# A change to a kernel

A Trainium2 kernel in Tile. Each change is traced through the code before it is run; then its result is given, and at the end why.

## The inputs

From the reference program:

~~~python
D_MODEL = 1024
BATCH = 1
SEQ = 1024
DEPTH = 1
N_META = 16
GLA_WIDTH = D_MODEL // 2
GLA_HEADS = 4
GLA_DV = GLA_WIDTH // GLA_HEADS
GLA_DK = GLA_DV // 2
GLA_QK = GLA_HEADS * GLA_DK
GATE_RANK = 16
GATE_NORM = 16.0
CHUNK = 64
SUB = 16
CONV_CH = D_MODEL - GLA_WIDTH
CONV_K = 3
D_FF = 4 * D_MODEL
EPS = 1e-6
PROJ_SIZES = (GLA_QK, GLA_QK, GLA_WIDTH, GLA_WIDTH, GATE_RANK, CONV_CH, CONV_CH, CONV_CH)
PROJ_WIDTH = 2 * GLA_QK + 2 * GLA_WIDTH + GATE_RANK + 3 * CONV_CH
_first_inputs = first_inputs
_narrow_inputs = first_inputs
HEAD_DIM = 64
W_FOX = (D_MODEL * 3 // 8) // HEAD_DIM * HEAD_DIM
N_HEADS_FOX = W_FOX // HEAD_DIM
CONV_CH_2 = D_MODEL // 4
W_DIL = D_MODEL - W_FOX - CONV_CH_2
N_HEADS_DIL = W_DIL // HEAD_DIM
DILATION_PAIRS = ((128, 1), (512, 4), (2048, 16))
CONV_K_2 = 31
FFN_CONV_K = 3
D_FF_2 = ((8 * D_MODEL // 3 + 127) // 128) * 128
Q_BLOCK = 128
OFF_QA = 0
OFF_KA = OFF_QA + W_FOX
OFF_VA = OFF_KA + W_FOX
OFF_FA = OFF_VA + W_FOX
def setup_inputs(seed=0):
    out = dict(first_inputs(seed))
    for name, value in second_inputs(seed + 1).items():
        if name != "x":
            out[name + "_2"] = value
    for name, value in third_inputs(seed + 2).items():
        if name != "x":
            out[name + "_3"] = value
    return out
def setup_inputs(seed=0):
    import zlib
    import numpy as np
    out = dict(_drawn_inputs(seed))
    spreads = {}
    factors = {'norm1_pre_3': 3.638, 'norm1_post_3': 3.91, 'b_pool_3': 3.636}
    for name, (base, spread) in spreads.items():
        noise = np.random.default_rng([zlib.crc32(name.encode()), seed]).standard_normal(out[name].shape)
        drawn = base * np.exp(spread * noise) if base else spread * noise
        out[name] = jnp.asarray(drawn.astype(out[name].dtype))
    for name, factor in factors.items():
        out[name] = (out[name] * factor).astype(out[name].dtype)
    return out
~~~

## The kernel

This version passes the check below. Parts that the changes do not touch are left out, as marked.

~~~python
from contextlib import ExitStack
import numpy as np
import concourse.bass as bass
import concourse.tile as tile
from concourse import mybir
F32 = mybir.dt.float32
F32R = mybir.dt.float32r
BF16 = mybir.dt.bfloat16
U8 = mybir.dt.uint8
AF = mybir.ActivationFunctionType
ALU = mybir.AluOpType
PSUM = bass.MemoryType.PSUM
DRAM = bass.MemoryType.DRAM
P = 128
D = 1024
T = 1024
KT = 8
NM = 16
EPS = 1e-6
NEG = -1e30
UW = 1056
HD = 64
VW = 130
SMALL = [
# ... lines 25 to 31 left out
SOFF = {}
# ... lines 33 to 36 left out
NS = _o
def _cols(w):
    k, n = w.shape
    return np.ascontiguousarray(w.reshape(k // P, P, n // P, P).transpose(2, 1, 0, 3))
def _pairs(w):
    n = w.shape[1]
    return np.ascontiguousarray(w.reshape(4, 2, P, n).transpose(0, 2, 1, 3))
def _feat(a):
    return np.ascontiguousarray(a.T.reshape(KT, P, a.shape[0]).transpose(1, 0, 2))
def lay_out(i):
# ... lines 47 to 53 left out
    w = i["w_in"][0]
    q, k, v, g, gr, cb, cc, cx = np.split(w, np.cumsum([256, 256, 512, 512, 16, 512, 512]), axis=1)
    a["w1_v"] = _pairs(np.concatenate([v, gr], 1))
    a["w1_qk"] = np.concatenate([_cols(k), _cols(q)])
    a["w1_g"] = _cols(g)
    a["w1_c"] = np.ascontiguousarray(
        np.stack([_cols(cc), _cols(cx), _cols(cb)], 1).reshape(12, P, KT, P))
    a["w1_gate"] = i["w_gate_up"][0]
    a["w1_out"] = _cols(i["w_out"][0])
# ... lines 63 to 96 left out
    def count(d):
        return sum(((d >= 0) & (d <= w) & (d % s == 0)).astype(np.float32)
                   for w, s in ((128, 1), (512, 4), (2048, 16)))
# ... lines 100 to 109 left out
    def __init__(self, ap, n, phase, kind="w", col=0):
        self.ap, self.n, self.phase, self.kind, self.col = ap, n, phase, kind, col
        self.hi = self.lo = self.raw = self.pool = self.grp = None
class Group:
    pass
class Stream:
    def __init__(self, k):
        self.k = k
        self.seq = []
        self.nd = self.ns = 0
        self.free = {"A": 4, "B": 0}
        self.pools = {}
        self.bphase = ()
        self.raws = []
        self.groom = [False, False]
    LEAD = 4.0
    def add(self, ap, n, phase, **kw):
        u = Unit(ap, n, phase, **kw)
        u.idx = len(self.seq)
        self.seq.append(u)
        return u
    def raw(self):
        p = self.raws.pop(0)
        self.raws.append(p)
        return p.tile([P, UW], F32, tag="raw", name="raw")
    def load(self):
        u = self.seq[self.nd]
        u.at = -100.0
        if u.ap is not None:
            u.raw = self.raw()
            self.k.nc.sync.dma_start(out=u.raw[:, :u.n], in_=u.ap)
            u.at = self.k.pe
        self.nd += 1
# ... lines 143 to 156 left out
    def _split(self):
# ... lines 158 to 172 left out
        else:
            self.free[u.pool] -= 1
            p = self.pools[u.pool]
            u.hi = p.tile([P, UW], F32R, tag="hi", name="whi")
            u.lo = p.tile([P, UW], F32R, tag="lo", name="wlo")
            src = u.raw
            L, R = slice(0, 512), slice(512, 1024)
# ... lines 180 to 198 left out
    def tick(self):
        self.k.ada_flush()
        if self.ns < self.nd and self.k.pe - self.seq[self.ns].at > self.LEAD:
            self._split()
    def get(self, u):
        while self.ns <= u.idx:
            if not self.k.ada_room():
                self.k.ada_flush(0)
            assert self._split(), "no slot"
        return u
    def done(self, u):
        self.free[u.pool] += 1
        u.hi = u.lo = None
HALVES = ((0, 512), (512, 1024))
class Kern:
    def __init__(self, tc, a, out):
        self.tc, self.nc, self.a, self.out = tc, tc.nc, a, out
        self.bgs = []
        self.due = {}
        self.pe = 0.0
        self.clk = {tc.nc.vector: 0.0, tc.nc.scalar: 0.0, tc.nc.gpsimd: 0.0}
        self.stacks = []
        self.ada_pend = []
        self.adap = None
    def col(self, name, j=0):
        o = SOFF[name] + j
        return self.sm[:, o:o + 1]
    def cols(self, name, n=8):
        return self.sm[:, SOFF[name]:SOFF[name] + n]
    def pool(self, name, bufs=1, space=None, side="left"):
        es = ExitStack()
        kw = {"side": side} if space is None else {"space": space}
        if space is PSUM:
            kw["side"] = side
        p = es.enter_context(self.tc.tile_pool(name=name, bufs=bufs, **kw))
        self.stacks.append(es)
        return p, es
    def count(self, eng, out, fixed, per):
        self.clk[eng] = max(self.clk[eng], self.pe) + fixed + per * out.free_size()
    def after(self, extra):
        return -max(max(self.clk.values()), self.pe) - extra
    def tt(self, out, a, b, op, eng=None):
        eng = eng or self.nc.vector
        eng.tensor_tensor(out=out, in0=a, in1=b, op=op)
        self.count(eng, out, 0.06, 1.05e-3 if eng is self.nc.vector else 2.3e-3)
    def stt(self, out, a, s, b, op0, op1):
        self.count(self.nc.vector, out, 0.06, 1.15e-3)
        self.nc.vector.scalar_tensor_tensor(out=out, in0=a, scalar=s, in1=b, op0=op0, op1=op1)
    def ts(self, out, a, s1, s2, op0, op1, eng=None):
        self.count(eng or self.nc.vector, out, 0.06, 0.6e-3 if eng is None else 1.2e-3)
        (eng or self.nc.vector).tensor_scalar(out=out, in0=a, scalar1=s1, scalar2=s2, op0=op0, op1=op1)
    def act(self, out, in_, f, bias=0.0, scale=1.0, **kw):
        self.count(self.nc.scalar, out, 0.1, 0.83e-3)
        if f == AF.Copy:
            self.nc.scalar.activation(out, in_, f, scale=scale, **kw)
        else:
            self.nc.scalar.activation(out, in_, f, bias=bias, scale=scale, **kw)
    def mm(self, out, l, r, s, e, grp=False):
        self.nc.tensor.matmul(out, l, r, start=s, stop=e, skip_group_check=grp)
        self.pe += r.free_size() * (4 if r.dtype == F32 else 1) / 2400.0
    def dma(self, out, in_):
        self.nc.sync.dma_start(out=out, in_=in_)
    def spill(self, dst, src):
        self.dma(dst, src.bitcast(F32))
    def load_r(self, dst, src):
        self.dma(dst.bitcast(F32), src)
    def split(self, hi, lo, src, eng=None):
        self.act(hi, src, AF.Copy)
        self.tt(lo, src, hi.bitcast(F32), ALU.subtract, eng)
    def ps(self):
        self.mmps.append(self.mmps.pop(0))
        return self.mmps[-1].tile([P, 512], F32, tag="mm", name="mm")
    def ax(self):
        while self.axps[0] in self.held:
            self.axps.append(self.axps.pop(0))
        self.axps.append(self.axps.pop(0))
        return self.axps[-1].tile([P, 512], F32, tag="ax", name="ax")
    def hold_now(self):
        assert sum(p not in self.held for p in self.axps) > 1
        t = self.ax()
        self.held[self.axps[-1]] = t
        return t
    def hold(self):
        while sum(p not in self.held for p in self.axps) < 2:
            yield 0.5
        return self.hold_now()
    def free(self, t):
        self.held = {p: x for p, x in self.held.items() if x is not t}
# ... lines 287 to 304 left out
    def bg(self, gen):
        self.bgs.append(gen)
        self.due[gen] = 0.0
        return gen
# ... lines 309 to 324 left out
    def step(self):
        self.fine(False)
    def wait(self, *gens):
        n = 0
        while any(g in self.bgs for g in gens) if gens else self.bgs:
            n += 1
            self.fine(False, gens if gens and n % 20 else list(self.bgs))
            if not gens:
                self.W.tick()
    def drain(self):
        self.wait()
    def mm3(self, ps, whi, wlo, xhi, xlo, first, last, grp=False):
        self.mm(ps, whi, xhi, first, False, grp)
        self.mm(ps, whi, xlo, False, False, grp)
        self.mm(ps, wlo, xhi, False, last, grp)
    def fm(self, u, ps, c0, c1, ks=range(KT), first=True, last=True):
        n = len(ks)
        for i, k in enumerate(ks):
            if i == 4:
                self.step()
            elif i % 2 == 0 and i:
                self.fine()
            w = slice(k * P, (k + 1) * P)
            self.mm3(ps, u.hi[:, w], u.lo[:, w], self.Hh[:, k, c0:c1], self.Hl[:, k, c0:c1],
                     first and i == 0, last and i == n - 1)
# ... lines 350 to 362 left out
    def feat(self, u, chunks, evac):
        self.W.get(u)
        for i, (c0, c1) in enumerate(chunks):
            ps = self.ps()[:, :c1 - c0]
            self.fm(u, ps, c0, c1)
            if i == len(chunks) - 1:
                self.W.done(u)
            evac(ps, c0, c1)
            self.W.tick()
            self.step()
            yield
    def run_(self, gen):
        for _ in gen:
            pass
    def rsqrt(self, v, p, n):
        s = self.smp.tile([P, 8], F32, tag="rs", name="rs")[:p, :n]
        r = self.smp.tile([P, 8], F32, tag="rr", name="rr")[:p, :n]
        t = self.smp.tile([P, 8], F32, tag="rt", name="rt")[:p, :n]
        self.act(s, v, AF.Sqrt)
        self.nc.vector.reciprocal(out=r, in_=s)
        self.tt(t, r, r, ALU.mult)
        self.tt(t, t, v, ALU.mult)
        self.ts(t, t, -0.5, 1.5, ALU.mult, ALU.add)
        self.tt(r, r, t, ALU.mult)
        return r
    def col_sums(self, ps, *srcs):
        for i in range(srcs[0].shape[-1] // P):
            for j, s in enumerate(srcs):
                self.mm(ps[:, i:i + 1], s[:, i * P:(i + 1) * P], self.ones[:, 0:1], j == 0,
                        j == len(srcs) - 1)
    def row_bcast(self, r, ps, nt=4, p=P, w=P):
        for i in range(nt):
            self.mm(ps[:, i * w:(i + 1) * w], r[:w, i:i + 1].to_broadcast([w, P]), self.ident[:w, :w],
                    True, True)
    def var_rstd(self, ps, nt, dim, p=P):
        v = self.smp.tile([P, 8], F32, tag="rv", name="rv")[:p, :nt]
        self.ts(v, ps, 1.0 / dim, EPS, ALU.mult, ALU.add)
        return self.rsqrt(v, p, nt)
    def rstd2(self, ps, nt):
        m2 = self.smp.tile([P, 4], F32, tag="m2", name="m2")[:, :nt]
        self.ts(m2, ps[:, 4:4 + nt], 1.0 / D, 0.0, ALU.mult, ALU.add)
        r1 = self.smp.tile([P, 4], F32, tag="r1", name="r1")[:, :nt]
        self.nc.vector.tensor_copy(r1, self.var_rstd(ps[:, :nt], nt, D))
        self.tt(m2, m2, r1, ALU.mult)
        self.tt(m2, m2, r1, ALU.mult)
        self.ts(m2, m2, 1.0, EPS, ALU.mult, ALU.add)
        r2 = self.rsqrt(m2, P, nt)
        self.tt(r2, r2, r1, ALU.mult)
        return r1, r2
    def acc(self):
        return self.ssp.tile([P, 1024], F32, tag="u", name="acc")
    def sq_add(self, acc, x, i, o=0, scale=1.0, eng=None):
        n = x.shape[-1]
        if i == 0 or i == KT - 1:
            d = o + 512 * (i > 0)
            self.act(acc[:, d:d + n], x, AF.Square, scale=scale)
        else:
            t = self.tp.tile([P, 512], F32, tag="t", name="sq")[:, :n]
            self.act(t, x, AF.Square, scale=scale)
            s = acc[:, o:o + n]
            self.tt(s, s, t, ALU.add, eng or self.nc.gpsimd)
    def acc_sums(self, ps, acc, o, n):
        self.col_sums(ps, acc[:, o:o + n], acc[:, 512 + o:512 + o + n])
    def norm_apply(self, part, rows, g, shift=None, keep=False):
        half, c0, c1 = part
        n, o = c1 - c0, c0 - half * 512
        pool = self.nc.gpsimd
        def rest(k, t):
            hi, lo = self.Hh[:, k, c0:c1], self.Hl[:, k, c0:c1]
# ... lines 432 to 445 left out
        for k in range(KT):
            x = self.X[half][:, k, o:o + n]
            t = x if keep else self.tp.tile([P, 512], F32, tag="t", name="nt")[:, :n]
# ... lines 449 to 454 left out
    def norm_gen(self, part, acc, g, shift=None, first=2.0, keep=False):
        half, c0, c1 = part
        n = c1 - c0
        yield self.after(first)
        ps = self.ax()
        self.acc_sums(ps, acc, c0 - half * 512, n)
        r = self.var_rstd(ps[:, :n // P], n // P, D)
        yield self.after(2.0)
        pb = yield from self.hold()
        self.row_bcast(r, pb, n // P)
        yield from self.norm_apply(part, pb[:, :n], g, shift, keep)
        self.free(pb)
# ... lines 467 to 483 left out
    def keep_x(self, half):
        c = half * 512
        for k in (0, 4):
            self.dma(self.xd[:, k:k + 4, c:c + 512], self.X[half][:, k:k + 4])
    def load_x(self, a=None):
        for half in (0, 1):
            c = half * 512
            for k in (0, 4):
                self.dma(self.X[half][:, k:k + 4], (self.xd if a is None else a)[:, k:k + 4, c:c + 512])
    def scale_x(self, half, g1, first=0.0):
        yield first
        pb = yield from self.hold()
        self.row_bcast(self.r1[half], pb)
        for k in range(KT):
            x = self.X[half][:, k]
            self.stt(x, x, g1[:, k:k + 1], pb, ALU.mult, ALU.mult)
            yield 1.0
        self.free(pb)
    def ada_room(self):
        return self.adap is not None and len(self.ada_pend) < 3
    def ada_unit(self, u):
        m = u.col
        acc = self.adap.tile([P, P], F32, tag="ada", name="ada")
        for k in range(KT):
            w = u.raw[:, k * P:(k + 1) * P]
            if k == 0:
                self.ts(acc, w, self.silc[:, 0:1], None, ALU.mult, ALU.bypass)
            else:
                self.stt(acc, w, self.silc[:, k:k + 1], acc, ALU.mult, ALU.add)
        self.ada_pend.append((m, acc, self.pe))
    def ada_flush(self, wait=8.0):
        while self.ada_pend and self.pe >= self.ada_pend[0][2] + wait:
            m, acc, _ = self.ada_pend.pop(0)
            ps = self.ax()
            self.mm(ps[:, 0:1], acc, self.ones[:, 0:1], True, True)
            self.tt(self.mod[:, m:m + 1], ps[:, 0:1], self.col("b_ada_3", m), ALU.add)
    CHUNKS = {"f1": [2, 2] + [4] * 7, "f2": [2] + [4] * 5, "f3": [2, 2] + [4] * 7}
    FIRST = {"f1": 8, "f2": 8, "f3": 12}
    PARTS = ((0, 0, 512), (1, 512, 768), (1, 768, 1024))
    def setup(self):
        nc = self.nc
        self.cst, _ = self.pool("cst")
        self.sm = self.cst.tile([P, NS], F32, name="smalls")
        self.ident = self.cst.tile([P, P], F32, name="ident")
        self.ones = self.cst.tile([P, P], F32, name="ones")
        self.mod = self.cst.tile([P, 48], F32, name="mod")
        self.silc = self.cst.tile([P, 8], F32, name="silc")
        for n in ("g12", "gA", "gg", "g2", "gp"):
            setattr(self, n, self.cst.tile([P, 8], F32, name=n))
        self.r1 = [self.cst.tile([P, 4], F32, name="r1_%d" % h) for h in (0, 1)]
# ... lines 534 to 539 left out
        self.Hh = self.Hp.tile([P, KT, T + NM], F32R, name="Hh")
        self.Hl = self.Hp.tile([P, KT, T + NM], F32R, name="Hl")
        self.drp, _ = self.pool("drp", 1, DRAM)
        self.mm2, _ = self.pool("mm2", 2, PSUM)
        self.ax2 = [self.pool("ax%d" % i, 1, PSUM)[0] for i in (0, 1)]
# ... lines 545 to 550 left out
        self.xd = self.drp.tile([P, KT, T], F32, name="xd")
        W, a = self.W, self.a
        S = self.S = {}
        def view3(n, ph, w, lo=0, hi=None):
            hi = a[w].shape[0] if hi is None else hi
            S.setdefault(n, []).extend(
                W.add(a[w][m].rearrange("p a b -> p (a b)"), a[w].shape[2] * a[w].shape[3], ph)
                for m in range(lo, hi))
        self.na = 0
        def ada(n):
            for _ in range(n):
                if self.na < 48:
                    W.add(a["w_ada"][self.na].rearrange("p a b -> p (a b)"), D, "ada", kind="ada",
                          col=self.na)
                    self.na += 1
        def ffn7(n, up, down, with_ada=0):
            U = a[up].shape[0] // 2
            S[n + "w"], S[n + "g"] = [], []
            def add(w, kind, g, n_=D):
                u = W.add(w, n_, n, kind=kind)
                u.grp = g
                return u
            def unit(m):
                return a[up][m].rearrange("p a b -> p (a b)")
            for g in range(self.FIRST[n]):
                S[n + "w"].append(W.add(unit(2 * g), D, n))
            for g in range(U):
                G = Group()
# ... lines 579 to 582 left out
            gd = S[n + "x"] = self.drp.tile([a[down].shape[0], P, T], F32, name="gd" + n)
# ... lines 584 to 611 left out
    def load_consts(self):
        self.dma(self.sm, self.a["smalls"])
        self.dma(self.ident, self.a["ident"])
    def open_x(self):
        xp, e1 = self.pool("xp", 1, None, "right")
        self.X = [xp.tile([P, KT, 512], F32, name="X%d" % h) for h in (0, 1)]
        self.tp, e2 = self.pool("tpx", 3, None, "right")
        self.x_es = [e2, e1]
        self.open_ss()
    def open_ss(self):
        self.ssp, e = self.pool("ssp", 2, None, "right")
        self.x_es.insert(0, e)
    def open_seven(self):
        self.close_ffn()
        self.x_es.pop(0).close()
        for i in (2, 3):
            p, e = self.pool("raw%d" % i, 1, None, "right")
            self.W.raws.insert(i - 2, p)
            self.x_es.insert(0, e)
        xp, self.ext_es = self.pool("ext", 1, None, "right")
        t2, t1, t4 = [xp.tile([P, 2, 4, 512], F32R, name=n) for n in ("t2", "t1", "t4")]
        self.t = [(t[:, 0], t[:, 1]) for t in (t1, t2, t4)]
    def drop_raws(self):
        self.W.raws = [p for p in self.W.raws if p.name in ("raw0", "raw1")]
    def close_x(self):
        for e in self.x_es:
            e.close()
    def open_ring(self, *phases, ada=False):
        self.W.pools["B"], e = self.pool("ringB", 2, None, "right")
        self.W.free["B"] = 2
        self.W.bphase = phases
        self.ffn_es = [e]
        if ada:
            self.adap, e = self.pool("adap", 3, None, "right")
            self.ffn_es.insert(0, e)
    def close_ffn(self):
        assert self.W.free["B"] == 2
        if self.adap:
            self.ada_flush(0)
            self.adap = None
        self.W.bphase = ()
        self.W.free["B"] = 0
        for e in self.ffn_es:
            e.close()
    def proj(self, us, evac, tail, ks=range(KT), cut=0, need=None, limit=2):
        W = self.W
# ... lines 658 to 692 left out
    def ready(self, part):
        self.wait(*(self.norms[c // 256] for c in range(part[1], part[2], 256)))
        while self.posted is not None and part[0] and len(self.posted) < 4:
            self.fine(False, [self.norms[3]])
# ... lines 697 to 717 left out
    def part7(self, u, o, piece, ps, first, last=True):
        for i in range(4):
            if i == 2:
                self.fine()
            w = slice(o + i * P, o + i * P + P)
            self.mm3(ps, u.hi[:, w], u.lo[:, w], piece[0][:, i], piece[1][:, i],
                     first and i == 0, last and i == 3, not first)
        self.W.tick()
        self.step()
    def up7(self, name):
# ... lines 728 to 730 left out
        M = len(first)
        W.groom = [False, False]
        sd = self.drp.tile([M, P, 512], F32, name="sd" + name)
        cd = self.drp.tile([M, P, 512], F32, name="cd" + name) if gated else None
        H = {(j, t): (Hh[:, 4 * j:4 * j + 4, 512 * t:512 * t + 512],
                      Hl[:, 4 * j:4 * j + 4, 512 * t:512 * t + 512]) for j in (0, 1) for t in (0, 1)}
        def relu2(dst, src, m, t, scale=1.0):
            self.act(dst, src, AF.Relu, scale=scale)
            self.act(dst, dst, AF.Square)
            nc.scalar.dma_start(out=gd[m, :, 512 * t:512 * t + 512], in_=dst)
        def conv(y, c, j):
            w = [self.col("ffn_conv_w_2", k * 44 + j) for k in range(3)]
            self.act(y, c, AF.Identity, bias=self.col("ffn_conv_b_2", j), scale=w[2])
            for k in (1, 2):
                self.stt(y[:, k:], c[:, :T - k], w[2 - k], y[:, k:], ALU.mult, ALU.add)
        def scratch():
            return self.tp.tile([P, 512], F32, tag="t", name="st")
# ... lines 748 to 773 left out
        def slot():
            n[0] += 1
            return X1[:, (n[0] - 1) % 8]
        def wide():
            n[0] += 1
            k = (n[0] - 1) % 8
            return self.X[k // 4][:, k % 4 * 2:k % 4 * 2 + 2].rearrange("p a b -> p (a b)")
        def start(g):
            ca = wide() if gated else None
            s1 = None
            if g < M:
                s1 = scratch() if gated else slot()
                nc.gpsimd.dma_start(out=s1, in_=sd[g])
                if gated:
                    nc.gpsimd.dma_start(out=ca[:, :512], in_=cd[g])
            return s1, ca
        if name == "f1":
            self.load_half(0)
        nxt = start(0)
        for g, G in enumerate(groups):
# ... lines 794 to 796 left out
            if gated:
                cb = wide()
                v, w, c22, c21 = ca[:, 512:], cb[:, :512], cb[:, 512:], cb[:, :512]
            else:
                v, w = slot(), slot()
# ... lines 802 to 832 left out
            if gated:
                yb = wide()
                conv(yb, cb, 22 + g)
            else:
                relu2(c21, c21, 2 * g + 1, 0)
# ... lines 838 to 854 left out
    def load_half(self, half):
        c = half * 512
        for k in (0, 4):
            self.nc.gpsimd.dma_start(out=self.X[half][:, k:k + 4], in_=self.xd[:, k:k + 4, c:c + 512])
    def down7(self, name, add, tail, quarters=False):
        W = self.W
# ... lines 861 to 916 left out
        def add(m, part, ps, first, last):
            half, c0, c1 = part
            o = c0 - half * 512
            x = self.X[half][:, m, o:o + c1 - c0]
            self.tt(x, x, ps, ALU.add)
            if last:
                if m == 0 and o == 0:
                    a1.append(self.acc())
                    a2.append(self.acc())
                self.sq_add(a1[half], x, m, o)
                self.sq_add(a2[half], x, m, o, g[:, m:m + 1], self.nc.vector)
        return add
    def logsig(self, out, z, e):
        self.stt(e, z, -1.0, z, ALU.mult, ALU.min)
        self.act(e, e, AF.Exp)
        self.act(e, e, AF.Ln, bias=1.0)
        self.stt(out, z, 0.0, e, ALU.min, ALU.subtract)
    def in_norm(self, xin, xs, c0, n):
        nt, p = (n // P, P) if n >= P else (1, n)
        c = slice(c0, c0 + n)
        ss, t = [xs.tile([P, 4, 256], F32, tag="xs", name="xs")[:, :, :n] for _ in range(2)]
# ... lines 938 to 950 left out
        for g in (0, 4):
            t = xs.tile([P, 4, 256], F32, tag="xs", name="xt")[:, :, :n]
# ... lines 953 to 959 left out
    def block1(self):
# ... lines 961 to 964 left out
        V = gp.tile([P, 9, 512], F32, name="V")
        q = gp.tile([P, 2, T], F32, name="q")
        kk = gp.tile([P, 2, T + NM], F32, name="kk")
        b = gp.tile([P, 2, T + NM], F32, name="b")
        dec = gp.tile([P, 2, 17], F32, name="dec")
        lvl = gp.tile([P, 7, P], U8, name="lvl")
        g0, g0_es = self.pool("gate0", 1, None, "right")
        wg = g0.tile([NM, 256], F32, name="wg")
        grt = g0.tile([P, 9, NM], F32, name="grt")
        xp, x_es = self.pool("xin", 1, None, "right")
        xin = xp.tile([P, KT, T + NM], F32, name="xin")
        xs, xs_es = self.pool("xs", 4, None, "right")
        chunks = [(0, 128), (128, 128), (256, 256), (512, 256), (768, 256), (T, NM)]
        def load(c0, n):
            if n < P:
                self.dma(xin[:, :, T:], a["mT"])
            else:
                for k in (0, 4):
                    self.dma(xin[:, k:k + 4, c0:c0 + n], a["xT"][:, k:k + 4, c0:c0 + n])
        load(*chunks[0])
        self.load_consts()
# ... lines 986 to 999 left out
        def norms():
            for c in range(2, 6):
                for _ in range(3 if c == 2 else 7):
                    yield
                next(norm[c])
                yield
                next(norm[c])
                ready[0] += 1
                if c < 5:
                    next(norm[c + 1])
# ... lines 1010 to 1014 left out
        next(norm[2])
        self.dma(wg, a["w1_gate"])
        for t in range(9):
            t0, n = t * P, (P if t < 8 else NM)
# ... lines 1019 to 1034 left out
        sg = sgp.tile([P, 4, T], F32, name="sg")
        g1, g1_es = self.pool("gate", 1, None, "right")
        def gates():
            lf = g1.tile([P, 7, P], F32, name="lf")
            self.dma(lf, a["lvl"])
            grT = g1.tile([NM, T + NM], F32, name="grT")
            zt = g1.tile([P, 2, T + NM], F32, name="zt")
            et = g1.tile([P, 2, T + NM], F32, name="et")
            mk = g1.tile([P, T + NM], F32, name="mk")
            nc.gpsimd.memset(mk, 1.0)
            nc.gpsimd.memset(mk[:, :T].rearrange("p (a b) -> p a b", b=64)[:, :, 0:1], 0.0)
            nc.gpsimd.memset(mk[:, T:T + 1], 0.0)
            for g in range(3):
                pt = self.ax()
# ... lines 1049 to 1092 left out
        yd = [self.drp.tile([3, P, T], F32, name="yc%d" % i) for i in range(2)]
        for m in range(4):
            cct = cp.tile([P, T + NM], F32, tag="cc", name="cct")
            yt = cp.tile([P, T], F32, tag="yt", name="yt")
# ... lines 1097 to 1107 left out
            def ev(ps, c0, c1):
# ... lines 1109 to 1119 left out
                hi = cp.tile([P, 512], F32R, tag="sh", name="sh")
                lo = cp.tile([P, 512], F32R, tag="sl", name="sl")
# ... lines 1122 to 1142 left out
    def gla(self, V, q, kk, b, sg, dec, lvl):
        nc = self.nc
        gw = self.gw
        kd = gw.tile([P, 2, NM], F32, tag="kdm", name="kdm", bufs=1)
# ... lines 1147 to 1154 left out
        kdT = gw.tile([NM, 256], F32, tag="kdTm", name="kdTm", bufs=1)
# ... lines 1156 to 1161 left out
        hs = gw.tile([P, 2, P], F32, tag="hs", name="hs", bufs=5)
# ... lines 1163 to 1166 left out
        def half4(ap, m):
            v = ap.rearrange("p a (n s m) -> p a n s m", s=2, m=m)
            return v[:, :, :, 0, :], v[:, :, :, 1, :]
        def elem(gi, m):
            sl = slice(gi * 256, gi * 256 + 256)
            f = gw.tile([P, 2, 256], F32, tag="f", name="f", bufs=3)
# ... lines 1173 to 1176 left out
            r = bl[:, :, :, m - 1:m].to_broadcast([P, 2, 128 // m, m])
            self.tt(fl, r, bl, ALU.subtract, nc.gpsimd)
            self.tt(fr, br, r, ALU.subtract, nc.gpsimd)
            self.act(f, f, AF.Exp)
            self.tt(fl, fl, kl, ALU.mult)
# ... lines 1182 to 1185 left out
        def ahead():
            if todo and len(fs) < 2:
                fs.append(elem(*todo.pop(0)))
        def norm(po, vs, so, gi):
            for par in range(2):
                sq = self.tp.tile([P, 512], F32, tag="t", name="sq")
# ... lines 1192 to 1205 left out
        for gi in range(4):
# ... lines 1207 to 1209 left out
            for par in range(2):
                t = gw.tile([P, 2, 2, P], F32, tag="A", name="At")
                nc.gpsimd.memset(t, 0.0)
                At.append(t)
            def pairs(l, lh, rh):
                pa = [self.ap_.tile([P, 2, 2, P], F32, tag="pa", name="pa") for _ in range(2)]
# ... lines 1216 to 1226 left out
            qe = gw.tile([P, 2, 256], F32, tag="qe", name="qe", bufs=1)
            ke = gw.tile([P, 2, 256], F32, tag="ke", name="ke", bufs=1)
# ... lines 1229 to 1231 left out
            k64 = ke.rearrange("p a (n c) -> p a n c", c=64)
            self.tt(k64, b64[:, :, :, 63:64].to_broadcast([P, 2, 4, 64]), b64, ALU.subtract, nc.gpsimd)
            self.act(ke, ke, AF.Exp)
            self.tt(ke, ke, kg, ALU.mult)
# ... lines 1236 to 1241 left out
            for i in range(2):
# ... lines 1243 to 1245 left out
                kT = gw.tile([P, 256], F32, tag="kT", name="kT", bufs=1)
# ... lines 1247 to 1251 left out
                for c in range(2):
# ... lines 1253 to 1258 left out
                    hn = gw.tile([P, 2, P], F32, tag="hs", name="hs", bufs=5)
# ... lines 1260 to 1268 left out
                f = fs.pop(0)
                pairs(l, f, f)
                ahead()
                yield
                yield
            vs = self.ax()
            po = [self.ap_.tile([P, 2, 2, P], F32, tag="pa", name="po") for _ in range(2)]
            for p in range(2):
                for i in range(2):
                    for par in range(2):
                        h = 2 * p + par
                        self.mm(po[par][:, p, i], V[:, 2 * gi + i, h * P:(h + 1) * P], At[par][:, p, i],
                                p == 0 and i == 0, False)
            for p in range(2):
                for i in range(2):
                    for c in range(2):
                        w = slice(i * P + c * 64, i * P + c * 64 + 64)
                        for par in range(2):
                            o = 64 * par
                            self.mm(po[par][:, p, i, c * 64:c * 64 + 64], st[2 * i + c][o:o + 64, p],
                                    qe[o:o + 64, p, w], False, p + i + c == 3)
            sv = sg.rearrange("p (a b) t -> p b a t", b=2)
            self.bg(norm(po, vs, [sv[:, par, :, sl] for par in range(2)], gi))
            yield
    def block2(self):
        nc, W, S, a = self.nc, self.W, self.S, self.a
        v = nc.vector
        dr = self.drp
        qd = [dr.tile([6, P, T], F32, name="qd%d" % i) for i in range(4)]
        vd = [dr.tile([6, P, 8, P], F32, name="vd%d" % i) for i in range(2)]
        augA = dr.tile([6, 6, T], F32, name="augA")
        augB = dr.tile([6, 4, T], F32, name="augB")
        yd = [dr.tile([2, P, T], F32, name="yd%d" % i) for i in range(2)]
        yf = dr.tile([3, P, T], F32, name="yf")
        self.flex(mm=2, ax=2)
        if self.ffn_es:
            self.close_ffn()
        self.tp, tp_es = self.pool("tp2", 2)
        stp, stp_es = self.pool("stg")
        vst = stp.tile([P, 6, P], F32R, name="vst")
        zf = stp.tile([P, 8, 6], F32, name="zf")
        cp, cp_es = self.pool("cv2")
        yc = [cp.tile([P, 30 + T], F32, name="yc%d" % m) for m in range(2)]
        ca = [cp.tile([P, T], F32, name="ca%d" % m) for m in range(2)]
        cb = cp.tile([P, T], F32, name="cb")
        def hilo():
            return [stp.tile([P, 512], F32R, tag=n, name=n) for n in ("qh", "ql")]
        NP = 12
        def conv():
            for m in range(2):
                while done[0] <= m:
                    yield
                w = [self.col("conv_w_2", t * 2 + m) for t in range(31)]
                def mul(t, o):
                    self.act(o, yc[m][:, t:t + T], AF.Copy, scale=w[t])
                self.ts(ca[m], yc[m][:, 0:T], w[0], self.col("conv_b_2", m), ALU.mult, ALU.add)
                mul(1, cb)
                todo = list(range(2, 1 + NP))
                nd = 30 - NP
                for i, t in enumerate(range(1 + NP, 31)):
                    self.stt(ca[m], yc[m][:, t:t + T], w[t], ca[m], ALU.mult, ALU.add)
                    if todo and (NP - 1 - len(todo)) * nd <= i * (NP - 1):
                        s = cp.tile([P, T], F32, tag="s", name="cs", bufs=2)
                        mul(todo.pop(0), s)
                        self.tt(cb, cb, s, ALU.add, nc.gpsimd)
                    if i % 3:
                        yield
                assert not todo
                yield
                self.tt(ca[m], ca[m], cb, ALU.add)
            for _ in range(5):
                yield
            for c0, c1 in self.CH2:
                pm = self.ax()
                for m in range(2):
                    self.mm(pm, self.ones, ca[m][:, c0:c1], m == 0, m == 1)
                mu = self.tp.tile([P, 512], F32, tag="t", name="mu")
                self.act(mu, pm, AF.Copy, scale=1.0 / 256)
                ss = cp.tile([P, T], F32, tag="s", name="css", bufs=2)
                for m in range(2):
                    x = ca[m][:, c0:c1]
                    self.tt(x, x, mu, ALU.subtract)
                    self.act(ss[:, m * 512:m * 512 + 512], x, AF.Square)
                yield
                yield
                ps = self.ax()
                self.col_sums(ps, ss[:, 0:512], ss[:, 512:T])
                r = self.var_rstd(ps[:, :4], 4, 256)
                yield
                yield
                pb = self.ax()
                self.row_bcast(r, pb)
                for m in range(2):
                    x = ca[m][:, c0:c1]
                    self.stt(x, x, self.col("cnorm_g_2", m), pb, ALU.mult, ALU.mult)
                    self.act(x, x, AF.Silu, bias=self.col("cnorm_b_2", m))
                    hi, lo = hilo()
                    self.split(hi, lo, x)
                    self.spill(yd[0][m, :, c0:c1], hi)
                    self.spill(yd[1][m, :, c0:c1], lo)
                yield
        done = [0]
        self.bg(conv())
        for m in range(2):
            v.memset(yc[m][:, 0:30], 0.0)
        for half, (c0, c1) in enumerate(self.CH2):
            for j in range(4):
                u, m = W.get(S["g2"][j]), j // 2
                ps = self.ps()
                self.fm(u, ps, c0, c1)
                if half:
                    W.done(u)
# ... lines 1381 to 1383 left out
                else:
                    t = self.tp.tile([P, 512], F32, tag="t", name="sgm")
# ... lines 1386 to 1411 left out
        def qk(u, i, scale, dst):
            def ev(ps, c0, c1):
                hi, lo = hilo()
                self.act(hi, ps, AF.Copy, scale=scale)
                self.stt(lo, ps, scale, hi.bitcast(F32), ALU.mult, ALU.subtract)
                self.spill(qd[dst][i, :, c0:c1], hi)
                self.spill(qd[dst + 1][i, :, c0:c1], lo)
            yield from self.feat(u, self.CH2, ev)
        def pair(i):
            yield from qk(S["qk2"][2 * i], i, 0.125, 0)
            yield from qk(S["qk2"][2 * i + 1], i, 1.0, 2)
        fp, fp_es = self.pool("fgt")
        def forget():
            zr = fp.tile([6, T], F32, name="zr")
            zs = fp.tile([6, T], F32, name="zs")
            bf = fp.tile([6, 1], F32, name="bf")
            on = fp.tile([6, T], F32R, name="on6")
            cr = fp.tile([6, T], F32, name="cr")
            h = [fp.tile([6, T], F32R, name=n) for n in ("ch", "cl", "nh", "nl")]
            self.dma(bf, a["b_forget"])
            v.memset(on.bitcast(F32), 1.0)
            yield
# ... lines 1434 to 1464 left out
        def dense():
            yield from values(S["vb2"], 384, 1)
            for i in (3, 4, 5):
                yield from pair(i)
        tb, tb_es = self.pool("tbl")
        identb = tb.tile([P, P], BF16, name="identb")
        v.tensor_copy(identb, self.ident)
        fox = tb.tile([P, 2, P], BF16, name="fox")
        dil = tb.tile([P, 3, T], BF16, name="dil")
        yp, yp_es = self.pool("yp")
        t = self.tp.tile([P, 512], F32, tag="t", name="tf")[:, 0:256].rearrange("p (a b) -> p a b", b=P)
        self.dma(t, a["fox"])
        v.tensor_copy(fox, t)
        t = yp.tile([P, 3, T], F32, tag="yT", name="tf")
        self.dma(t, a["dil"])
        for j in range(3):
            self.act(dil[:, j], t[:, j], AF.Copy)
# ... lines 1482 to 1485 left out
        def fox_in():
            for c0, c1 in self.CH2:
                for f in range(3):
                    t = self.tp.tile([P, 512], F32, tag="t", name="fi")
                    self.dma(t, yf[f, :, c0:c1])
                    yield 6.0
                    self.split(self.Hh[:, f, c0:c1], self.Hl[:, f, c0:c1], t)
# ... lines 1493 to 1526 left out
        def tail(part):
            half = part[0]
            if half == 0:
                self.ada_flush(0)
                self.ts(self.gA, self.mod[:, 8:16], 1.0, 1.0, ALU.mult, ALU.add)
                self.tt(self.gA, self.gA, self.cols("norm1_pre_3"), ALU.mult)
                self.tt(self.g12, self.gA, g, ALU.mult)
            return self.norm2_gen(part, a1[half], a2[half], self.g12, self.mod[:, 0:8], g)
        self.down7("f2", self.add_ffn(a1, a2, g), tail)
    def wait_branch(self, half):
        while half not in self.branches or self.branches[half] in self.bgs:
            self.fine(False, list(self.bgs))
    def attention(self, at):
        nc = self.nc
        sk, ep, yp = at["sk"], at["ep"], at["yp"]
        LAG = 4
        def load(h):
            br, hh = divmod(h, 6)
            pr, o = (h // 2), 64 * (h % 2)
            A1 = sk.tile([P, T], F32R, tag="A1", name="A1")
            A2 = sk.tile([70, T], F32R, tag="A2", name="A2")
            B1 = sk.tile([P, T], F32R, tag="B1", name="B1")
            B2 = sk.tile([70, T], F32R, tag="B2", name="B2")
            qh, ql, kh, kl = (t[pr, o:o + 64] for t in at["qd"])
            self.load_r(B1[0:64], qh)
            self.load_r(B1[64:128], qh)
            self.load_r(A1[0:64], kh)
            self.load_r(A1[64:128], kl)
            self.load_r(A2[0:64], kh)
            self.load_r(B2[0:64], ql)
            if br == 0:
                self.load_r(A2[64:70], at["augA"][hh])
                self.load_r(B2[64:68], at["augB"][hh])
            else:
                self.load_r(A2[64:66], at["augA"][0, 0:2])
            return dict(h=h, br=br, A1=A1, A2=A2, B1=B1, B2=B2)
        V = [sk.tile([P, 8, VW], F32R, name="V%d" % i, bufs=1) for i in (0, 1)]
        for t in V:
            nc.vector.memset(t[:, :, 128:VW].bitcast(F32), 1.0)
        def load_v(c):
            c["V"] = V[c["h"] % 2]
            self.load_r(c["V"][:, :, 0:P], at["vd"][c["br"]][c["h"] % 6])
        def scores(c, j):
            if j < 4:
                qt, c0, n = j, 0, (j + 1) * P
            else:
                qt, ch = 4 + (j - 4) // 2, (j - 4) % 2
                c0, n = (0, 512) if ch == 0 else (512, (qt - 3) * P)
            br = c["br"]
            kq = 68 if br == 0 else 64
            ps = self.ax()[:, :n]
            qs, ks = slice(qt * P, qt * P + P), slice(c0, c0 + n)
            self.mm(ps, c["B1"][:, qs], c["A1"][:, ks], True, False)
            diag = c0 + n == (qt + 1) * P
            self.mm(ps, c["B2"][:kq, qs], c["A2"][:kq, ks], False, br == 0 and not diag)
            if br == 1:
                o = 896 - qt * P + c0
                self.mm(ps, at["identb"], at["dil"][:, 0, o:o + n], False, True)
            elif diag:
                self.mm(ps[:, n - P:], at["identb"], at["fox"][:, 0], False, True)
            if j == 0:
                c["mx"] = ep.tile([P, 16], F32, tag="mx", name="mx")
            col = qt if c0 == 0 else 8 + qt
            nc.vector.tensor_reduce(out=c["mx"][:, col:col + 1], in_=ps, axis=mybir.AxisListType.X,
                                    op=ALU.max)
            if j == 11:
                mx = c["mx"]
                self.tt(mx[:, 4:8], mx[:, 4:8], mx[:, 12:16], ALU.max)
        def maxima(c):
            mx = c["mx"]
            pt = self.ax()
            nc.tensor.transpose(pt[:8, :P], mx[:, 0:8], self.ident)
            mh = ep.tile([8, P], F32R, tag="mh", name="mh")
            ml = ep.tile([8, P], F32R, tag="ml", name="ml")
            self.act(mh, pt[:8, :P], AF.Copy, scale=-1.0)
            self.stt(ml, pt[:8, :P], -1.0, mh.bitcast(F32), ALU.mult, ALU.subtract)
            o = 68 if c["br"] == 0 else 64
            for r, t in ((0, mh), (1, ml)):
                self.dma(c["B2"][o + r:o + r + 1, :].rearrange("o (a b) -> o a b", b=P).bitcast(F32),
                         t.bitcast(F32))
        ST = []
        for kt in range(8):
            if kt < 4:
                ST += [(kt, kt * P, 512 - kt * P), (kt, 512, 512)]
            else:
                ST.append((kt, kt * P, T - kt * P))
        def probs(c, j):
            kt, q0, n = ST[j]
            br = c["br"]
            kq = 70 if br == 0 else 66
            ps = self.ax()[:, :n]
            ks, qs = slice(kt * P, kt * P + P), slice(q0, q0 + n)
            diag = q0 == kt * P
            self.mm(ps, c["A1"][:, ks], c["B1"][:, qs], True, False)
            self.mm(ps, c["A2"][:kq, ks], c["B2"][:kq, qs], False, br == 0 and not diag)
            o = q0 - kt * P
            if br == 1:
                self.mm(ps, at["identb"], at["dil"][:, 1, o:o + n], False, True)
            elif diag:
                self.mm(ps[:, :P], at["identb"], at["fox"][:, 1], False, True)
            e = ep.tile([P, 512], F32, tag="e", name="e", bufs=3)[:, :n]
            self.act(e, ps, AF.Exp)
            if br == 1:
                self.tt(e, e, at["dil"][:, 2, o:o + n], ALU.mult)
            c["e"].append(e)
        def probs2(c, j):
            n = ST[j][2]
            e = c["e"].pop(0)
            ph = ep.tile([P, 512], F32R, tag="ph", name="ph", bufs=LAG)[:, :n]
            pl = ep.tile([P, 512], F32R, tag="pl", name="pl", bufs=LAG)[:, :n]
            self.split(ph, pl, e)
            c["p"].append((ph, pl))
        def pv(c, j):
            kt, q0, n = ST[j]
            ph, pl = c["p"].pop(0)
            if j == 0:
                c["O"] = [self.op_.tile([P, 512], F32, tag="o%d" % i, name="o%d" % i) for i in (0, 1)]
            half = q0 // 512
            o = c["O"][half][:, q0 % 512:q0 % 512 + n]
            v = c["V"]
            self.mm(o[0:66], v[:, kt, 64:VW], ph, kt == 0, False)
            self.mm(o[0:64], v[:, kt, 0:64], ph, False, False)
            self.mm(o[0:66], v[:, kt, 64:VW], pl, False, kt == 4 * half + 3)
        def finish(c, half):
            br, hh = divmod(c["h"], 6)
            if hh == 0 and half == 0:
                if br:
                    self.wait_branch(0)
                    self.wait_branch(1)
                    self.branches = {}
                    self.fox_done = True
                self.yT = yp.tile([P, 3, T], F32, tag="yT", name="yT")
            o = c["O"][half]
            y = self.yT
            p = hh % 2 * 64
            r = 64 * (1 - half) + p // 2
            self.act(rows[r:r + 1], o[64:65], AF.Copy)
            self.act(y[p:p + 64, hh // 2, half * 512:half * 512 + 512], o[0:64], AF.Copy)
            if p:
                self.bg(divide(y, br, hh // 2, half))
        def divide(y, br, t, half):
            yield self.after(0.5)
            ps = self.ax()
            b = 64 * (1 - half)
            for i in range(4):
                self.mm(ps[:, 2 * i:2 * i + 2], rows[b:b + 33, i * P:(i + 1) * P],
                        self.ident[b:b + 33, b:b + 33:32], True, True)
            r = yp.tile([P, 4, 2], F32, tag="rd", name="rd", bufs=2)
            nc.vector.reciprocal(out=r.rearrange("p a b -> p (a b)"), in_=ps[:, 0:8])
            rb = self.tp.tile([P, 512], F32, tag="t", name="rb")
            nc.vector.tensor_copy(rb.rearrange("p (a b) -> p a b", b=64),
                                  r.rearrange("p a (b o) -> p (a b) o", o=1).to_broadcast([P, 8, 64]))
# ... lines 1679 to 1687 left out
        def branch(br, y, half):
            c = slice(half * 512, half * 512 + 512)
            s = self.tp.tile([P, 512], F32, tag="t", name="bs")
            self.act(s, y[:, 0, c], AF.Square)
            for f in (1, 2):
                t = self.tp.tile([P, 512], F32, tag="t", name="bt")
# ... lines 1694 to 1702 left out
            for f in range(3):
# ... lines 1704 to 1707 left out
                else:
                    self.dma(at["yf"][f, :, c], x)
        rows = yp.tile([P, 512], F32, name="rows")
        nc.vector.memset(rows, 0.0)
# ... lines 1712 to 1756 left out
    def block3(self):
        nc, W, S, a = self.nc, self.W, self.S, self.a
        v, gp = nc.vector, nc.gpsimd
        self.flex(mm=2, ax=2)
        if self.ffn_es:
# ... lines 1762 to 1764 left out
        vg = bp.tile([P, 8, 512], F32, name="vg")
        ws = bp.tile([P, 4, P], F32, name="ws")
        tril = bp.tile([P, P], F32, name="tril")
        bsp = bp.tile([P, 4, P], F32, name="bsp")
        lnv = bp.tile([P, 2, 512], F32, name="lnv")
        mv = bp.tile([P, 8, 2], F32, name="mv")
        s6 = bp.tile([P, 8, 6], F32, name="s6")
        vrs = bp.tile([P, 8], F32, name="vrs")
        def consts():
            self.dma(ws, a["wsp"])
            self.dma(tril, a["tril"])
            self.dma(bsp.rearrange("p a b -> p (a b)"), a["bsp"].partition_broadcast(P))
            for j in range(2):
                self.dma(lnv[:, j], a["lnv"][j:j + 1].partition_broadcast(P))
            for h in range(4):
                self.tt(ws[:, h], ws[:, h], tril, ALU.mult, gp)
            self.tt(self.gg, self.mod[:, 16:24], self.cols("norm1_post_3"), ALU.mult, gp)
            self.ts(self.g2, self.mod[:, 32:40], 1.0, 1.0, ALU.mult, ALU.add, gp)
            self.tt(self.g2, self.g2, self.cols("norm2_pre_3"), ALU.mult, gp)
            self.tt(self.gp, self.mod[:, 40:48], self.cols("norm2_post_3"), ALU.mult, gp)
        def norm_v(g):
            c = slice(4 * g, 4 * g + 4)
            vr = self.smp.tile([P, 8], F32, tag="rv", name="vr")[:, :4]
            self.ts(vr, mv[:, c, 1], 1.0, EPS, ALU.mult, ALU.add)
            v.tensor_copy(vrs[:, c], self.rsqrt(vr, P, 4))
            for t in range(4 * g, 4 * g + 4):
                yield
                x = vg[:, t]
                self.ts(x, x, mv[:, t, 0:1], vrs[:, t:t + 1], ALU.subtract, ALU.mult)
                self.tt(x, x, lnv[:, 0], ALU.mult, gp)
                yield
                self.tt(x, x, lnv[:, 1], ALU.add)
# ... lines 1797 to 1816 left out
        u_ = bu.tile([P, 4, T], F32, name="u_")
        zp, zp_es = self.pool("zb", 1, None, "right")
        zb = zp.tile([P, 4, T], F32, name="zb")
        wab = [zp.tile([P, T], F32, name="w%d" % i) for i in (0, 1)]
        wpl = zp.tile([P, 4, P], F32, name="wpl")
        rcn = zp.tile([P, 4, 16], F32, name="rcn")
        self.dma(wpl, a["w_pool"])
        self.dma(rcn, a["rcnt"])
        def pools():
            for g in range(4):
# ... lines 1827 to 1847 left out
        def spatial():
            for h in range(4):
                for g, (c0, c1) in enumerate(self.CH2):
# ... lines 1851 to 1856 left out
                    t = self.tp.tile([P, 512], F32, tag="t", name="sgt")
# ... lines 1858 to 1874 left out
        def ev(ps, c0, c1):
            self.act(u_[:, j, c0:c1], ps, AF.Gelu_apprx_tanh)
            if j == 3:
                self.wait(pl)
                for k in (4, 5, 6, 7, 0, 1, 2):
                    src = zb[:, k - 4, c0:c1] if k > 3 else u_[:, k, c0:c1]
                    self.split(self.Hh[:, k, c0:c1], self.Hl[:, k, c0:c1], src, gp if k % 2 else None)
            ready[1] += 1
# ... lines 1883 to 1888 left out
        def need(half):
            while ready[2] <= half:
                self.fine(False, list(self.bgs))
        def evac(m, part, ps, i):
            half, c0, c1 = part
            o = c0 - half * 512
            if not M:
# ... lines 1896 to 1902 left out
                M.extend(self.hp.tile([P, KT, 512], F32, tag="h%d" % h, name="M%d" % h) for h in (0, 1))
# ... lines 1904 to 1959 left out
        def take_slots():
            ts = []
            for q in "AB":
                while W.free[q] and len(ts) < 8:
                    W.free[q] -= 1
                    for n in ("hi", "lo"):
                        t = W.pools[q].tile([P, UW], F32R, tag=n, name="xr").bitcast(F32)[:, :T]
                        t = t.rearrange("p (a b) -> p a b", b=512)
                        k = len(ts)
                        self.dma(t, self.xd[:, k:k + 2, 0:512])
                        ts.extend((t[:, 0], t[:, 1]))
            xr.append(ts)
        def tail(part):
# ... lines 1973 to 1975 left out
            if half and len(xr) < 2:
                t = self.hp.tile([P, KT, 512], F32, tag="h0", name="xr")
                self.dma(t, self.xd[:, :, 512:])
                xr.append([t[:, k] for k in range(KT)])
            yield self.after(1.0)
# ... lines 1981 to 1986 left out
            for k in range(KT + 1):
# ... lines 1988 to 1990 left out
                if k:
                    f = self.X[half][:, k - 1, o:o + n]
                    x = xr[half][k - 1]
                    self.tt(f, f, x[:, o:o + n], ALU.add, gp if not half or k % 2 else None)
                    self.dma(self.out[:, k - 1, c0:c1], f)
                yield 1.2 * n / 512
            self.free(pb)
        self.down7("f3", add, tail, quarters=True)
    def run(self):
        self.setup()
        self.block1()
        self.block2()
        self.block3()
        self.drain()
        for es in reversed(self.stacks):
            es.close()
def body(tc, a, out):
    Kern(tc, a, out).run()
def kernel(**inputs):
# ... lines 2010 to 2014 left out
    a = {n[3:]: nc.dram_tensor(n, x.shape, mybir.dt.from_np(x.dtype), kind="ExternalInput").ap()
         for n, x in arrays.items()}
    out = nc.dram_tensor("out", (P, KT, T), F32, kind="ExternalOutput").ap()
# ... lines 2018 to 2023 left out
~~~

## The check

Each version is built for the chip and then run in the instruction-level simulator with its race detector on. The run must end, and the outputs must be finite and agree with the reference within bounds. A version can fail by a data race, a semaphore race, a deadlock, NaN or inf, wrong values, a read of memory that it has not written, or a refusal by the build. The simulator fills memory that was never written with NaN and refuses most reads of bytes that still belong to an earlier tile. Tile gives a tile its slot at its first write; tiles of one tag take their slots in the order in which the code first writes them, while other ready work may be reordered; a deadlock over slots is found when the kernel is built.

## Change 1, to the kernel above

~~~diff
--- before.py
+++ after.py
@@ -1594,6 +1594,10 @@
                 self.tt(mx[:, 4:8], mx[:, 4:8], mx[:, 12:16], ALU.max)
         def maxima(c):
             mx = c["mx"]
+            if c["h"] == 6:
+                dbg = self.drp.tile([P, 16], F32, name="dbgmx")
+                self.dma(dbg, mx)
+                self.dbge = self.drp.tile([12, P, 512], F32, name="dbge")
             pt = self.ax()
             nc.tensor.transpose(pt[:8, :P], mx[:, 0:8], self.ident)
             mh = ep.tile([8, P], F32R, tag="mh", name="mh")
@@ -1628,6 +1632,8 @@
             self.act(e, ps, AF.Exp)
             if br == 1:
                 self.tt(e, e, at["dil"][:, 2, o:o + n], ALU.mult)
+            if c["h"] == 6:
+                self.dma(self.dbge[j, :, :n], e)
             c["e"].append(e)
         def probs2(c, j):
             n = ST[j][2]
~~~

### Trace

1. The hunks.
 - Hunk 1, in `maxima`: for head 6 it takes a DRAM tile `dbg` [128,16] from `self.drp`, copies the whole SBUF tile `mx` into it by `self.dma(dbg, mx)`, and takes a DRAM tile `self.dbge` [12,128,512]. No PSUM, and no SBUF tag is added.
 - Hunk 2, in `probs`: for head 6 it copies `e` (tag "e", bufs=3, n columns) into `self.dbge[j, :, :n]`.

2. Is the new DMA legal? `self.dma` issues on `nc.sync`, with SBUF source and DRAM destination. Both sides are F32, so there is no cast. The Trainium skill's DMA page ties casts to the GpSimd queue, and none is asked for here. Shapes: [128,16] against [128,16], where `mx` is `ep.tile([P, 16], F32, tag="mx", name="mx")`. PSUM is not an operand. Legal.

3. Which bytes of `mx` are written before `dbg` reads them? The writers are the reduction in `scores` and the fold at j == 11. `col = qt if c0 == 0 else 8 + qt` decides the column.
 - j=0: qt=0, c0=0, col 0. j=1: col 1. j=2: col 2. j=3: qt=3, c0=0, col 3.
 - j=4: (4-4)//2=0, qt=4, ch=0, c0=0, col 4.
 - j=5: qt=4, ch=1, c0=512, n=(4-3)*128=128, col 12.
 - j=6: qt=5, col 5. j=7: qt=5, c0=512, col 13.
 - j=8, 9: cols 6 and 14. j=10, 11: qt=7, cols 7 and 15.
 - At j=11: `self.tt(mx[:, 4:8], mx[:, 4:8], mx[:, 12:16], ALU.max)` writes cols 4..7 again.
 The written set is 0..7 and 12..15. Columns 8..11 would need 8+qt with qt in 0..3, but c0=512 occurs only where qt is at least 4. No trip reaches them.

4. Does anything else fill columns 8..11? The tile is made in `if j == 0: c["mx"] = ep.tile(...)`, and no memset follows in `scores`. The pre-change readers touch only `mx[:, 0:8]` (the transpose) and `mx[:, 4:8]`, `mx[:, 12:16]`, so the passing code never needed the gap. An earlier head's `mx` in the same slot skips the same four columns, so reuse of the slot does not fill them. Lines 1712-1756, which drive these functions, are left out; no printed line writes the gap.

5. What does the DMA then read? For head 6 each of 128 partitions gives 16 words, four of which, 16 bytes, were never written under this tile. They hold either the simulator's NaN fill or data of an earlier tile that occupied the bytes before `ep` was opened. In the first case it is a read of unwritten memory, in the second a read of bytes still belonging to another tile, which the simulator refuses. Tile's dependency on the writes orders the DMA after the reductions, but ordering does not supply missing bytes.

6. Is the guard ever true? `load` takes `br, hh = divmod(h, 6)`, and `finish` waits for the first branch when `hh == 0` and `br` is 1, which is head 6. `maxima` must run for it, because `probs` with br=1 uses kq=66 and rows 64, 65 of `B2` are written only there. The read is therefore met.

7. Is `self.dbge` set before `probs` uses it? It is set in `maxima` for head 6, and those `B2` rows are needed by the same head's `probs`. The calling lines are left out, but that need fixes the order. Index range: `ST` has 4*2+4 = 12 entries, so j runs 0..11 against 12 planes. Widths: j=0 gives (0,0,512), n=512; j=5 is (2,512,512); the last is (7,896,128). All fit in 512.

8. Is the `e` read sound? `self.act(e, ps, AF.Exp)` fills all n columns, and for head 6 br=1, so the multiply rewrites them before the DMA in code order. `probs2` only reads `e` in `split`. The next writer of that slot is held by Tile until the DMA has read. This can delay but not cycle, since for its data the DMA waits only on `e` itself.

9. DRAM room and names: `dbg` and `dbge` take default tags from distinct names in a bufs=1 pool, each made once. Their SBUF cost is nil.

10. Weighing. The outputs do not depend on either dump, so wrong values are not expected. The `e` dump closes. The `mx` dump is certain on every schedule to read columns 8..11, which nothing wrote. NaN as a separate failure is a weaker candidate, since it would only be the symptom of that read. The forecast is a read of unwritten or stale bytes, met at head 6's `self.dma(dbg, mx)`.

Verdict before the run: it reads memory that it has not written, or goes out of bounds (chance of passing: 9 in 100).

### Result

The version read memory that it had not written, or went out of bounds.

~~~text
RuntimeError: Attempt to read data for sbuf tensor mx_12505 (id: 1204) accessed memory that's potentially conflicting with
  - X0_3486 (line 617, 
~~~

## Trying a fix

Steps 3 to 5 found it: columns 8 to 11 of the tile "mx" are never written, yet `self.dma(dbg, mx)` reads all 16. The message's mx_12505 is that tile; X0_3486, line 617, is the earlier `X%d` tile of `open_x` whose bytes they still are. The message is cut there.

~~~diff
--- before.py
+++ after.py
@@ -1597,5 +1597,6 @@
             if c["h"] == 6:
                 dbg = self.drp.tile([P, 16], F32, name="dbgmx")
-                self.dma(dbg, mx)
+                self.dma(dbg[:, 0:8], mx[:, 0:8])
+                self.dma(dbg[:, 12:16], mx[:, 12:16])
                 self.dbge = self.drp.tile([12, P, 512], F32, name="dbge")
             pt = self.ax()
~~~

The two copies read columns 0 to 7 and 12 to 15, exactly the twelve that `scores` and its fold write, so no stale byte is touched. Columns 8 to 11 of `dbg` stay unwritten in DRAM, and nothing reads them. The new risk is one more small DMA; no tile or slot is added. The dump of `e` covers only its n written columns. A second fault hidden behind the first is possible but unlikely. Chance of passing: 90 in 100.

The patched version passed the check.

The pass confirms that the rest of `mx` is readable and that the `e` dump, which the first run never reached, closes; it was not run on a chip. The patch cures the fault by reading only written columns. It gives up columns 8 to 11 of `dbg`, which stay unwritten in DRAM. Another place to mend is `if j == 0:` in `scores`, where a memset of the new tile would allow the whole copy; that was not run.

## Why change 1 failed

The deciding rule is the check's: the simulator refuses most reads of bytes that still belong to an earlier tile, and this DMA's read of `mx` is one of them. The printed part of the message gives an owner and no columns; that the gap is the refused part follows from the code, and the patched version, which leaves out just those columns, bears it out.

Before the change the same gap existed, but the readers took only `mx[:, 0:8]`, `mx[:, 4:8]` and `mx[:, 12:16]`.

On a chip the copy would put stale words into `dbg`, which no printed line reads, so by the code the output would not change: only the checker objects (not run).

The trace in hindsight. Step 3 decided it, and its column count holds when recounted. Step 6 showed that the guard for head 6 is met.

Step 5 left two cases open, NaN fill or an earlier tile's bytes. The message decides for the second, and the doubt in step 10 about NaN as a separate failure goes with it.

Recounted and right: 12 entries in `ST`, widths 512 at j=0 and j=5 and 128 at the last.

Step 4 rested partly on the left-out driving lines, and step 7 on the unseen order of the calls to `maxima` and `probs`. The first run stopped at `mx`; the patched version went on through the `e` dump, so its pass agrees with steps 7 and 8.

To carry over. When a debug copy reads a whole tile, list the columns the code writes and compare them with the columns the copy reads. A gap that no earlier reader touched is harmless until the copy reads it: in the simulator the read is refused where the bytes still belong to an earlier tile.
